# A change to a kernel

A Trainium2 kernel in Tile. Each change is traced through the code before it is run; then its result is given, and at the end why.

## The inputs

From the reference program:

~~~python
D_MODEL = 1024
BATCH = 1
SEQ = 2048
DEPTH = 1
D_MIX = 2 * D_MODEL
D_MLSTM = D_MIX // 2
NH_MLSTM = 8
DH_MLSTM = D_MLSTM // NH_MLSTM
MLSTM_CHUNK = 128
D_LRU = D_MIX - D_MLSTM
NB_LRU = 8
BS_LRU = D_LRU // NB_LRU
LRU_C = 8.0
CONV_W = 4
N_EXPERTS = 32
N_GROUPS = 8
EXPERTS_PER_GROUP = N_EXPERTS // N_GROUPS
TOP_K = 2
D_FF = D_MODEL // 2
MOE_BLOCK = 128
DEEPNORM_ALPHA = (2 * DEPTH) ** 0.25
DEEPNORM_BETA = (8 * DEPTH) ** -0.25
LN_EPS = 1e-5
N_IN = 4 * D_MLSTM + 2 * NH_MLSTM + 2 * D_LRU
IN_SPLITS = (2 * D_MLSTM, 3 * D_MLSTM, 4 * D_MLSTM, 4 * D_MLSTM + NH_MLSTM,
             4 * D_MLSTM + 2 * NH_MLSTM, 4 * D_MLSTM + 2 * NH_MLSTM + D_LRU)
kernel_name = "hymba_mlstm_rglru_deepnorm_grouped_moe"
~~~

The reference program's inputs, by name, type and shape:

~~~text
x: float32 [1, 2048, 1024]
c: float32 [1, 1024]
w_ada: float32 [1, 1024, 6144]
b_ada: float32 [1, 6144]
w_in: float32 [1, 1024, 6160]
b_in: float32 [1, 6160]
w_conv_m: float32 [1, 4, 2048]
b_conv_m: float32 [1, 2048]
mh_norm_g: float32 [1, 1024]
w_conv_r: float32 [1, 4, 1024]
b_conv_r: float32 [1, 1024]
w_a: float32 [1, 8, 128, 128]
b_a: float32 [1, 1024]
w_x: float32 [1, 8, 128, 128]
b_x: float32 [1, 1024]
lru_lambda: float32 [1, 1024]
lru_norm_g: float32 [1, 1024]
w_out: float32 [1, 2048, 1024]
w_router: float32 [1024, 32]
b_router: float32 [32]
w_gate: float32 [1, 32, 1024, 512]
w_up: float32 [1, 32, 1024, 512]
w_down: float32 [1, 32, 512, 1024]
ln_g: float32 [1, 2, 1024]
ln_b: float32 [1, 2, 1024]
~~~

## The kernel

This version passes the check below. Parts that the changes do not touch are left out, as marked.

~~~python
import math
import concourse.bass as bass
import concourse.tile as tile
from concourse import mybir
from concourse.masks import make_identity
F32 = mybir.dt.float32
F32R = mybir.dt.float32r
I32 = mybir.dt.int32
AF = mybir.ActivationFunctionType
ALU = mybir.AluOpType
PSUM = bass.MemoryType.PSUM
DRAM = bass.MemoryType.DRAM
P = 128
D = 1024
S = 2048
KD = D // P
NT = S // P
CH = 512
NCHUNK = S // CH
JC = CH // P
NH = 8
EPS = 1e-5
ALPHA = 2.0 ** 0.25
NE = 32
DFF = 512
BIG = 1e30
LROW = S // P * NE
GC0 = math.sqrt(2.0 / math.pi)
GC1 = GC0 * 0.044715
SQRT_DH = math.sqrt(128.0)
def bc(ap, shape):
    return ap.to_broadcast(shape)
class Slots:
    def __init__(self):
        self.n = 0
        self.pieces = {}
    def at(self, d, f):
        self.pieces.setdefault(self.n + d, []).append(f)
    def end(self):
        n = self.n
        self.n += 1
        for f in self.pieces.pop(n, []):
            f()
    def drain(self):
        while self.pieces:
            self.end()
def mixer_phase(tc, A, cn, y_dram, rows_dram, dec_dram, mods_dram):
# ... lines 48 to 57 left out
    with es:
        kp = es.enter_context(tc.tile_pool(name="kp", bufs=1, reuse_waits="tile"))
        sp = es.enter_context(tc.tile_pool(name="sp", bufs=4, reuse_waits="tile"))
        xp = es.enter_context(tc.tile_pool(name="xp", bufs=4, reuse_waits="tile"))
        ps = es.enter_context(tc.tile_pool(name="ps", bufs=1, space=PSUM, reuse_waits="tile"))
        start = tc.tile_pool(name="start", bufs=1, reuse_waits="tile")
        stp = start.__enter__()
        def mm(*a, **k):
            tc.keep_in_program_order(nc.tensor.matmul(*a, **k))
        def tpose(o, i, idn=ident):
            tc.keep_in_program_order(nc.tensor.transpose(o, i, idn))
        def X(shape=(P, D)):
            return xp.tile(list(shape), F32, tag="x", name="x")
        def T(tag, bufs=1, shape=(P, CH), dt=F32):
            return tp.tile(list(shape), dt, tag=tag, name=tag, bufs=bufs)
        def pacc():
            return ps.tile([P, CH], F32, tag="acc", name="acc", bufs=3)
        def ptr():
            return ps.tile([P, CH], F32, tag="tr", name="tr", bufs=2)
        stA = stp.tile([P, P], F32, name="stA")
# ... lines 78 to 83 left out
        def load_x(c):
            zt[c] = []
            for j in range(JC):
                x = X()
                r0 = c * CH + j * P
                nc.sync.dma_start(x, A["x"][0, r0:r0 + P, :])
                zt[c].append(x)
        def norm_x(c):
            for x in zt[c]:
                st = sp.tile([P, 2, 6], F32, tag="st", name="st")
                for i in range(2):
                    nc.vector.bn_stats(st[:, i, :], x[:, i * 512:(i + 1) * 512])
                mv = sp.tile([P, 2], F32, tag="mv", name="mv")
                nc.vector.bn_aggr(mv, st.rearrange("p a b -> p (a b)"))
                rs = sp.tile([P, 1], F32, tag="rs", name="rs")
                nc.vector.tensor_scalar(rs, mv[:, 1:2], EPS, None, ALU.add)
                nc.gpsimd.tensor_tensor(rs, rs, expm[:, 0:1], ALU.pow)
                nc.vector.tensor_scalar(x, x, mv[:, 0:1], rs, ALU.subtract, ALU.mult)
        load_x(0)
        wa_t = []
        for k in range(KD):
            wa = stp.tile([P, 2 * D], F32, tag="wa", name="wa", bufs=4)
            nc.sync.dma_start(wa, A["w_ada"][0, k * P:(k + 1) * P, 0:2 * D])
            wa_t.append(wa)
        stB = stp.tile([P, P], F32, name="stB")
# ... lines 109 to 114 left out
        colA = kp.tile([P, P], F32, name="colA")
        colB = kp.tile([P, P], F32, name="colB")
# ... lines 117 to 121 left out
        cc = kp.tile([P, KD], F32, name="cc")
        ch_ = sp.tile([P, KD], F32, tag="s8", name="ch_")
# ... lines 124 to 126 left out
        acc1 = stp.tile([P, 2 * D], F32, name="acc1")
        pm = kp.tile([P, 16], F32, name="pm")
# ... lines 129 to 142 left out
        sh1 = kp.tile([P, KD], F32, name="sh1")
        sc1 = kp.tile([P, KD], F32, name="sc1")
        nc.vector.tensor_add(sh1, pm[:, 0:8], colA[:, 104:112])
        nc.vector.scalar_tensor_tensor(sc1, pm[:, 8:16], 1.0, colA[:, 112:120], ALU.add, ALU.add)
        cwm = kp.tile([P, 64], F32, name="cwm")
        nc.vector.tensor_scalar(cwm, colA[:, 0:64], 0.5, None, ALU.mult)
        cbm = kp.tile([P, 16], F32, name="cbm")
        nc.vector.tensor_scalar(cbm, colB[:, 48:64], 0.5, None, ALU.mult)
        hbo = kp.tile([P, 8], F32, name="hbo")
# ... lines 152 to 154 left out
        hbg = kp.tile([P, 16], F32, name="hbg")
        nc.vector.tensor_scalar(hbg, colB[:, 72:88], 0.5, None, ALU.mult)
        def log1p_exp_neg_abs(x, z, p, w):
            nc.scalar.activation(z, x, AF.Abs)
            nc.scalar.activation(z, z, AF.Exp, scale=-1.0)
            nc.vector.tensor_scalar(p, z, 2.0, None, ALU.add)
            nc.vector.reciprocal(p, p)
            nc.vector.tensor_mul(z, z, p)
            nc.vector.tensor_mul(w, z, z)
            nc.vector.tensor_scalar(p, w, 1.0 / 17.0, None, ALU.mult)
            for q in (15, 13, 11, 9, 7, 5, 3):
                nc.vector.scalar_tensor_tensor(p, p, 1.0 / q, w, ALU.add, ALU.mult)
            nc.vector.scalar_tensor_tensor(z, p, 1.0, z, ALU.add, ALU.mult)
            nc.vector.tensor_scalar(z, z, 2.0, None, ALU.mult)
        lam = colA[:, 120:128]
        spz = kp.tile([P, 8], F32, name="spz")
        lp1 = sp.tile([P, 8], F32, tag="s8", name="lp1")
        lp2 = sp.tile([P, 8], F32, tag="s8", name="lp2")
# ... lines 173 to 175 left out
        sp2 = kp.tile([P, 8], F32, name="sp2")
        sp4 = kp.tile([P, 8], F32, name="sp4")
        nc.vector.tensor_scalar(sp2, spz, 2.0, None, ALU.mult)
        nc.vector.tensor_scalar(sp4, spz, -4.0, None, ALU.mult)
        cst = kp.tile([P, NH, 130], F32, name="cst")
        c4 = [None]
        hst = kp.tile([P, 8], F32, name="hst")
        halo = kp.tile([P, 24, 3], F32, name="halo")
# ... lines 184 to 186 left out
        for i in range(2):
            v_ = kp.tile([P, JC, 130], F32, name=f"vaug{i}")
            nc.gpsimd.memset(v_[:, :, 128:130], 1.0)
            vaug.append(v_)
        decb = kp.tile([P, 2, NH, JC], F32, name="decb")
        colsC = [kp.tile([P, JC, 24], F32, name=f"colsC{i}") for i in range(2)]
        gcar = kp.tile([NH, 1], F32, name="gcar")
        nc.gpsimd.memset(gcar, 0.0)
        bif = kp.tile([40, 1], F32, name="bif")
        nc.gpsimd.memset(bif, 0.0)
        stk = kp.tile([40, CH], F32, name="stk")
        nc.gpsimd.memset(stk, 0.0)
        wif = stp.tile([P, KD * 40], F32, name="wif").rearrange("p (k n) -> p k n", n=40)
        nc.gpsimd.memset(wif, 0.0)
        nc.sync.dma_start(wif[:, :, 0:8], w_in[:, 4096:4104].rearrange("(k p) n -> p k n", p=P))
        nc.sync.dma_start(wif[:, :, 32:40], w_in[:, 4104:4112].rearrange("(k p) n -> p k n", p=P))
        nc.sync.dma_start(bif[0:8], A["b_in"][0, 4096:4104].rearrange("(h o) -> h o", o=1))
        nc.sync.dma_start(bif[32:40], A["b_in"][0, 4104:4112].rearrange("(h o) -> h o", o=1))
        ifh = kp.tile([P, KD, 40], F32R, name="ifh")
        ifl = kp.tile([P, KD, 40], F32R, name="ifl")
        nc.scalar.activation(ifh, wif, AF.Copy)
        nc.vector.tensor_sub(ifl, wif, ifh.bitcast(F32))
        start.__exit__(None, None, None)
        tp = es.enter_context(tc.tile_pool(name="tp", bufs=1, reuse_waits="tile"))
        rp = es.enter_context(tc.tile_pool(name="rp", bufs=2, reuse_waits="tile"))
        wp = es.enter_context(tc.tile_pool(name="wp", bufs=5, reuse_waits="tile"))
        up = es.enter_context(tc.tile_pool(name="up", bufs=2, reuse_waits="tile"))
        uT = {}
        def emit_uT(c):
            uh = up.tile([P, KD, CH], F32R, tag="uh", name="uh")
            ul = up.tile([P, KD, CH], F32R, tag="ul", name="ul")
            uT[c] = (uh, ul)
            return [lambda ks=ks: emit_uT_k(c, ks) for ks in ((0, 1), (2, 3), (4, 5), (6, 7))]
        def emit_uT_k(c, ks):
            uh, ul = uT[c]
            for k in ks:
                t = ptr()
                for j in range(JC):
                    tpose(t[:, j * P:(j + 1) * P], zt[c][j][:, k * P:(k + 1) * P])
                u = T("th" if k % 2 else "y", 1 if k % 2 else 2)
                nc.scalar.activation(uh[:, k, :], t, AF.Identity, scale=sc1[:, k:k + 1], bias=sh1[:, k:k + 1])
                if c == 0 and k % 2 == 0:
                    nc.vector.tensor_scalar(u, t, sc1[:, k:k + 1], sh1[:, k:k + 1], ALU.mult, ALU.add)
                else:
                    nc.scalar.activation(u, t, AF.Identity, scale=sc1[:, k:k + 1], bias=sh1[:, k:k + 1])
                nc.vector.tensor_sub(ul[:, k, :], u, uh[:, k, :].bitcast(F32))
        LRU, HEAD = (4112, 5136), (0, 1024, 2048, 3072)
        order = [(LRU, 0), (LRU, 1), (HEAD, 0)] + [u for n in range(1, NH - 1) for u in ((HEAD, n), (LRU, n + 1))]
        order.append((HEAD, NH - 1))
        seq = [base + n * P for half in range(2) for bases, n in order for base in bases]
        wq = {}
        wstate = {"next": 0, "free": 5}
        def load_w(most=99):
            while wstate["free"] > 0 and wstate["next"] < min(len(seq), most):
                i = wstate["next"]
                col = seq[i]
                raw = rp.tile([P, KD, P], F32, tag="raw", name="raw")
                nc.sync.dma_start(raw, w_in[:, col:col + P].rearrange("(k p) n -> p k n", p=P))
                wh = wp.tile([P, KD, P], F32R, tag="wh", name="wh")
                wl = wp.tile([P, KD, P], F32R, tag="wl", name="wl")
                nc.scalar.activation(wh, raw, AF.Copy)
                nc.vector.tensor_sub(wl, raw, wh.bitcast(F32))
                wq[i] = (wh, wl)
                wstate["next"] += 1
                wstate["free"] -= 1
        def proj(wh, wl, c, m=P):
            uh, ul = uT[c]
            p = pacc()
            n = 0
            for k in range(KD):
                for a, b in ((wh, ul), (wh, uh), (wl, uh)):
                    mm(p[:m], a[:, k, :], b[:, k, :], start=(n == 0), stop=(n == 3 * KD - 1))
                    n += 1
            return p
        slots = Slots()
        at, end_slot = slots.at, slots.end
        def gates(c):
            p = proj(ifh, ifl, c, 40)
            ift = T("kw", 1)[0:40]
            nc.scalar.activation(ift, p[0:40], AF.Identity, bias=bif)
            cc_ = colsC[c % 2]
            r = {}
            def g1():
                t = ptr()[:, :JC * 40].rearrange("p (j n) -> p j n", n=40)
                for j in range(JC):
                    tpose(t[:, j, :], ift[:, j * P:(j + 1) * P], ident[:40, :40])
                r["i"] = t[:, :, 0:8]
                f = sp.tile([P, JC, NH], F32, tag="gf", name="gf", bufs=1)
                nc.vector.tensor_copy(f, t[:, :, 32:40])
                z, q, w = (sp.tile([P, JC, NH], F32, tag=x_, name=x_, bufs=1) for x_ in ("gz", "gq", "gw"))
                log1p_exp_neg_abs(f, z, q, w)
                nc.vector.scalar_tensor_tensor(f, f, 0.0, z, ALU.min, ALU.subtract)
                r["lf"] = f
            def g2():
                pb = ptr()[:, 480:480 + JC * NH].rearrange("p (j n) -> p j n", n=NH)
                mm(pb, tri, r["lf"], start=True, stop=True)
                ab = sp.tile([P, JC, 40], F32, tag="ab", name="ab", bufs=1)
                nc.vector.tensor_copy(ab[:, :, 8:40], bc(pb[:, :, None, :], [P, JC, 4, NH]))
                nc.vector.tensor_sub(ab[:, :, 0:8], r["i"], ab[:, :, 32:40])
                nc.vector.tensor_copy(cc_[:, :, 0:8], ab[:, :, 0:8])
                r["ab"] = ab
            def g3():
                t = ptr()
                for j in range(JC):
                    tpose(t[0:40, j * P:(j + 1) * P], r["ab"][:, j, :])
                a, b, g = T("cvq", 2)[0:NH], T("cvq", 2)[0:NH], T("v", 1)[0:NH]
                nc.scalar.activation(a, t[0:8], AF.Copy)
                nc.scalar.activation(b, t[32:40], AF.Copy)
                mp = sp.tile([NH, JC], F32, tag="mp", name="mp")
                nc.vector.tensor_copy(mp[:, 0:1], gcar)
                for j in range(JC):
                    js = slice(j * P, (j + 1) * P)
                    e_ = (j + 1) * P
                    nc.vector.tensor_tensor_scan(g[:, js], ones[0:NH], a[:, js], mp[:, j:j + 1], ALU.mult, ALU.max)
                    nxt = mp[:, j + 1:j + 2] if j < JC - 1 else gcar
                    nc.vector.tensor_add(nxt, g[:, e_ - 1:e_], b[:, e_ - 1:e_])
                g3_ = g.rearrange("h (j t) -> h j t", t=P)
                nc.sync.dma_start(rows_dram[0, :, c * CH:(c + 1) * CH], g)
                wi = T("y", 2)[0:NH]
                nc.vector.tensor_sub(wi.rearrange("h (j t) -> h j t", t=P), bc(mp[:, :, None], [NH, JC, P]), g3_)
                nc.scalar.activation(wi, wi, AF.Exp)
                nc.sync.dma_start(rows_dram[1, :, c * CH:(c + 1) * CH], wi)
                dc = sp.tile([NH, JC], F32, tag="dc", name="dc")
                nc.vector.tensor_sub(dc, mp, g[:, P - 1:CH:P])
                nc.scalar.activation(dc, dc, AF.Exp)
                nc.sync.dma_start(dec_dram[c], dc)
                nc.sync.dma_start(decb[:, c % 2], dec_dram[c:c + 1].to_broadcast([P, NH, JC]))
                nc.vector.tensor_sub(a.rearrange("h (j t) -> h j t", t=P),
                                     a.rearrange("h (j t) -> h j t", t=P), bc(g3_[:, :, P - 1:P], [NH, JC, P]))
                nc.scalar.activation(stk[0:8], a, AF.Exp)
                nc.vector.tensor_add(b, b, g)
                nc.scalar.activation(stk[32:40], b, AF.Exp, scale=-1.0)
            def g4():
                t = ptr()[:, :JC * 40].rearrange("p (j n) -> p j n", n=40)
                for j in range(JC):
                    tpose(t[:, j, :], stk[:, j * P:(j + 1) * P], ident[:40, :40])
                nc.vector.tensor_copy(cc_[:, :, 8:16], t[:, :, 0:8])
                nc.vector.tensor_scalar(cc_[:, :, 16:24], t[:, :, 32:40], SQRT_DH, None, ALU.mult)
            at(1, g1)
            at(3, g2)
            at(4, g3)
            at(6, g4)
            end_slot()
        def conv(x, w0, w1, w2, w3, bias, tag):
            y = T(tag, 2)
            nc.gpsimd.tensor_scalar(y, x[:, 0:CH], w0, bias, ALU.mult, ALU.add)
            for s_, w in ((1, w1), (2, w2), (3, w3)):
                op = nc.vector.scalar_tensor_tensor(y, x[:, s_:s_ + CH], w, y, ALU.mult, ALU.add)
            tc.keep_in_program_order(op)
            return y
        def evac_halo(p, hi, bias, tag):
            x = T(tag, 1, (P, CH + 4))
            nc.vector.tensor_copy(x[:, 0:3], halo[:, hi, :])
            nc.scalar.activation(x[:, 3:3 + CH], p, AF.Identity, bias=bias)
            nc.vector.tensor_copy(halo[:, hi, :], x[:, CH:CH + 3])
            return x
        def head(h, c, W):
            cc_ = colsC[c % 2]
            cs_ = slice(c * CH, (c + 1) * CH)
            va = vaug[c % 2]
            gB = T("gB", 2)
            nc.sync.dma_start(gB, rows_dram[0, h:h + 1, cs_].to_broadcast([P, CH]))
            wB = T("wB", 2)
            nc.sync.dma_start(wB, rows_dram[1, h:h + 1, cs_].to_broadcast([P, CH]))
            qk = {}
            for nm in ("q", "k"):
                p = proj(*W[nm][:2], c)
                W[nm][2]()
                n = h if nm == "q" else 8 + h
                xx = evac_halo(p, n, colB[:, n:n + 1], "x" + nm)
                y = conv(xx, cwm[:, n:n + 1], cwm[:, 16 + n:17 + n], cwm[:, 32 + n:33 + n],
                         cwm[:, 48 + n:49 + n], cbm[:, n:n + 1], "cv" + nm)
                th = T("th", 1)
                nc.scalar.activation(th, y, AF.Tanh)
                nc.vector.scalar_tensor_tensor(y, th, 1.0, y, ALU.add, ALU.mult)
                qk[nm] = y
                end_slot()
            q, k = qk["q"], qk["k"]
            for j in range(JC):
                js = slice(j * P, (j + 1) * P)
                nc.vector.scalar_tensor_tensor(gB[:, js], gB[:, js], cc_[:, j, h:h + 1], mask,
                                               ALU.subtract, ALU.max)
            nc.scalar.activation(gB, gB, AF.Exp, scale=-1.0)
            nc.gpsimd.tensor_mul(wB, wB, q)
            p = proj(*W["v"][:2], c)
            W["v"][2]()
            v = T("v", 1)
            nc.scalar.activation(v, p, AF.Identity, bias=colB[:, 16 + h:17 + h])
            end_slot()
            p = proj(*W["o"][:2], c)
            W["o"][2]()
            o = T("o", 2)
            nc.scalar.activation(o, p, AF.Tanh, scale=0.5, bias=hbo[:, h:h + 1])
            kw = T("kw", 1)
            cv = [T("cv%d" % j, 1, (P, 130)) for j in (1, 2, 3)]
            if c % 2 == 0:
                c4[0] = T("cv4", 1, (P, 130))
                cv = [cst[:, h, :]] + cv + [c4[0]]
            else:
                cv = [c4[0]] + cv + [cst[:, h, :]]
            hn = T("hn", 1)
            def p1():
                t = ptr()
                for j in range(JC):
                    tpose(t[:, j * P:(j + 1) * P], v[:, j * P:(j + 1) * P])
                nc.scalar.activation(va[:, :, 0:P], t.rearrange("p (j e) -> p j e", e=P), AF.Copy)
                t = ptr()
                for j in range(JC):
                    tpose(t[:, j * P:(j + 1) * P], k[:, j * P:(j + 1) * P])
                nc.vector.tensor_mul(kw.rearrange("p (j e) -> p j e", e=P), t.rearrange("p (j e) -> p j e", e=P),
                                     bc(cc_[:, :, 8 + h:9 + h], [P, JC, P]))
                sc = ps.tile([P, CH], F32, tag="sc", name="sc", bufs=1)
                for j in range(JC):
                    js = slice(j * P, (j + 1) * P)
                    mm(sc[:, js], k[:, js], q[:, js], start=True, stop=True)
                nc.vector.tensor_mul(gB, sc, gB)
            def p2():
                for pr in range(JC // 2):
                    cu = ps.tile([P, 2, 130], F32, tag="pair", name="pair", bufs=2)
                    for jj in range(2):
                        j = 2 * pr + jj
                        mm(cu[:, jj, 0:129], kw[:, j * P:(j + 1) * P], va[:, j, 0:129], start=True, stop=True)
                    for jj in range(2):
                        j = 2 * pr + jj
                        if c == 0 and j == 0:
                            nc.vector.tensor_copy(cv[1][:, 0:129], cu[:, jj, 0:129])
                        else:
                            nc.vector.scalar_tensor_tensor(cv[j + 1][:, 0:129], cv[j][:, 0:129],
                                                           decb[:, c % 2, h, j:j + 1], cu[:, jj, 0:129],
                                                           ALU.mult, ALU.add)
            def p3():
                for pr in range(JC // 2):
                    nm_ = ps.tile([P, 2, 130], F32, tag="pair", name="pair", bufs=2)
# ... lines 420 to 426 left out
                    mv = sp.tile([P, 2, 2], F32, tag="mv2", name="mv2")
                    for jj in range(2):
                        st = sp.tile([P, 6], F32, tag="st1", name="st1")
                        nc.vector.bn_stats(st, nm_[:, jj, 0:P])
                        nc.vector.bn_aggr(mv[:, jj, :], st)
                    dd = sp.tile([P, 2], F32, tag="dd", name="dd")
# ... lines 433 to 442 left out
            def p4():
                t = ptr()
                for j in range(JC):
                    tpose(t[:, j * P:(j + 1) * P], hn[:, j * P:(j + 1) * P])
                y = T("y", 2)
                nc.vector.scalar_tensor_tensor(y, o, 1.0, t, ALU.add, ALU.mult)
                nc.sync.dma_start(y_dram[h, :, cs_], y)
            at(0, p1)
            at(1, p2)
            at(2, p3)
            at(4, p4)
            end_slot()
        def lru(b, c, W):
# ... lines 456 to 467 left out
            nc.scalar.activation(g, p, AF.Identity, bias=colB[:, 40 + b:41 + b])
            g2 = T("l4", 1)
            nc.scalar.activation(g2, g, AF.Square)
            nc.gpsimd.tensor_scalar(g2, g2, GC1, GC0, ALU.mult, ALU.add)
            nc.vector.tensor_mul(g2, g2, g)
            nc.scalar.activation(g2, g2, AF.Tanh)
            nc.vector.scalar_tensor_tensor(g, g2, 1.0, g, ALU.add, ALU.mult)
            def q1():
                pr_ = pacc()
# ... lines 477 to 496 left out
            def q2():
                t1 = ptr()
                for j in range(JC):
                    tpose(t1[:, j * P:(j + 1) * P], g[:, j * P:(j + 1) * P])
                nc.scalar.activation(hn, t1, AF.Square)
                ss = sp.tile([P, JC], F32, tag="ss", name="ss")
                nc.vector.tensor_reduce(ss, hn.rearrange("p (j e) -> p j e", e=P), mybir.AxisListType.X, ALU.add)
                nc.vector.tensor_scalar(ss, ss, 1.0 / P, 4.0 * EPS, ALU.mult, ALU.add)
                nc.gpsimd.tensor_tensor(ss, ss, expm[:, 0:JC], ALU.pow)
                nc.vector.tensor_mul(hn.rearrange("p (j e) -> p j e", e=P), t1.rearrange("p (j e) -> p j e", e=P),
                                     bc(ss[:, :, None], [P, JC, P]))
            def q3():
                t2 = ptr()
                for j in range(JC):
                    tpose(t2[:, j * P:(j + 1) * P], hn[:, j * P:(j + 1) * P])
                y = T("y", 2)
                nc.scalar.activation(y, t2, AF.Copy)
                nc.sync.dma_start(y_dram[8 + b, :, c * CH:(c + 1) * CH], y)
            at(1, q1)
            at(4, q2)
            at(6, q3)
            end_slot()
        def ada_part(i):
            acc = X()
            was = {}
            def load(k):
                if k < KD:
                    was[k] = X()
                    nc.sync.dma_start(was[k], A["w_ada"][0, k * P:(k + 1) * P, (2 + i) * D:(3 + i) * D])
            def step(k):
                load(k + 2)
                wa = was.pop(k)
                if k == 0:
                    op = nc.vector.tensor_scalar(acc, wa, cc[:, 0:1], None, ALU.mult)
                else:
                    op = nc.vector.scalar_tensor_tensor(acc, wa, cc[:, k:k + 1], acc, ALU.mult, ALU.add)
                tc.keep_in_program_order(op)
            def row():
                row = X()[0:1]
                nc.sync.dma_start(row, A["b_ada"][:, (2 + i) * D:(3 + i) * D])
                for q in range(2):
                    p = pacc()
                    mm(p[0:1], ones[:, 0:1], acc[:, q * CH:(q + 1) * CH], start=True, stop=True)
                    nc.vector.tensor_add(row[:, q * CH:(q + 1) * CH], row[:, q * CH:(q + 1) * CH], p[0:1])
                if i == 2:
                    nc.vector.tensor_scalar(row, row, 1.0, None, ALU.add)
                nc.sync.dma_start(mods_dram[i:i + 1], row)
            load(0)
            load(1)
            for k in range(KD):
                at(k, lambda k=k: step(k))
            at(KD, row)
        for f in emit_uT(0):
            f()
# ... lines 551 to 555 left out
        def take(names, last):
            W = {}
            for nm in names:
                i = wi_[0]
                wi_[0] += 1
                def done():
                    if last[0]:
                        wstate["free"] += 1
                        load_w()
                W[nm] = (*wq.pop(i), done)
            return W
        def unit(f, idx, cs, names):
            last = [False]
            W = take(names, last)
            for n, c in enumerate(cs):
                last[0] = (n == len(cs) - 1)
                yield
                f(idx, c, W)
        for half in range(2):
            cs = (2 * half, 2 * half + 1)
            for q, f in enumerate(emit_uT(1) if half == 0 else ()):
                at(min(q + 1, 3), f)
            gates(cs[0])
            for q, f in enumerate(emit_uT(3) if half == 1 else ()):
                at(q, f)
            two = [unit(lru, n, cs, ("x", "g")) for n in range(2)]
            for u in two + two:
# ... lines 583 to 586 left out
            for n, (bases, i) in enumerate(order[2:]):
# ... lines 588 to 591 left out
                for k, _ in enumerate(units):
                    if half == 0 and n == len(order) - 3 and k == 1:
                        for q, f in enumerate(emit_uT(2)):
                            at(q, f)
                if half == 0 and n in (2, 4, 6, 8):
                    ada_part(n // 2 - 1)
# ... lines 598 to 604 left out
def out_phase(tc, A, cn, y_dram, mods_dram, z_dram, u2_dram, lists):
# ... lines 606 to 608 left out
    with ExitStack() as es:
        kp = es.enter_context(tc.tile_pool(name="kp2", bufs=1, reuse_waits="tile"))
        xp = es.enter_context(tc.tile_pool(name="xp2", bufs=3, reuse_waits="tile"))
        tp = es.enter_context(tc.tile_pool(name="tp2", bufs=2, reuse_waits="tile"))
        sp = es.enter_context(tc.tile_pool(name="sp2", bufs=2, reuse_waits="tile"))
        rp = es.enter_context(tc.tile_pool(name="rp2", bufs=2, reuse_waits="tile"))
        wob = es.enter_context(tc.tile_pool(name="wob", bufs=1, reuse_waits="tile"))
        woa = es.enter_context(tc.tile_pool(name="woa", bufs=1, reuse_waits="tile"))
        ps = es.enter_context(tc.tile_pool(name="ps2", bufs=2, space=PSUM, reuse_waits="tile"))
        slots = Slots()
        def mm(*a, **k):
            tc.keep_in_program_order(nc.tensor.matmul(*a, **k))
        def tpose(o, i, idn=ident):
            tc.keep_in_program_order(nc.tensor.transpose(o, i, idn))
        woh = [None] * 16
        wol = [None] * 16
        for m in range(16):
            pool = wob if m < 2 else woa
            woh[m] = pool.tile([P, D], F32R, name=f"woh{m}")
            wol[m] = pool.tile([P, D], F32R, name=f"wol{m}")
        order = list(range(15, -1, -1))
        def X(name):
            return xp.tile([P, D], F32, tag="x", name=name)
        def load_wo(m):
            raw = X("raw")
            nc.sync.dma_start(raw, A["w_out"][0, m * P:(m + 1) * P, :])
            nc.scalar.activation(woh[m], raw, AF.Copy, scale=gcol[:, m:m + 1])
            nc.vector.scalar_tensor_tensor(wol[m], raw, gcol[:, m:m + 1], woh[m].bitcast(F32),
                                           ALU.mult, ALU.subtract)
        ysp = {}
        def load_y(t):
            hs = {}
            for q in (1, 0):
                raw = rp.tile([P, 8, P], F32, tag="yr", name="yr", bufs=2)
                nc.sync.dma_start(raw, y_dram[8 * q:8 * q + 8, :, t * P:(t + 1) * P].rearrange("k p t -> p k t"))
                h = rp.tile([P, 8, P], F32R, tag="yh", name="yh", bufs=3)
                lo = rp.tile([P, 8, P], F32R, tag="yl", name="yl", bufs=3)
                nc.scalar.activation(h, raw, AF.Copy)
                nc.vector.tensor_sub(lo, raw, h.bitcast(F32))
                hs[q] = (h, lo)
            ysp[t] = hs
# ... lines 650 to 655 left out
        for nm, src in (("g1", mods_dram[0:1]), ("sh2", mods_dram[1:2]), ("sc2", mods_dram[2:3]),
                        ("lg", A["ln_g"][0, 0:1]), ("lb", A["ln_b"][0, 0:1])):
            rowt[nm] = kp.tile([P, D], F32, name="row_" + nm)
# ... lines 659 to 661 left out
        wr = kp.tile([P, KD, NE], F32, name="wr")
        brow = kp.tile([P, NE], F32, name="brow")
        nc.sync.dma_start(wr, A["w_router"].rearrange("(k p) n -> p k n", p=P))
        nc.sync.dma_start(brow, A["b_router"].rearrange("(o n) -> o n", o=1).to_broadcast([P, NE]))
        it8 = kp.tile([P, 8], F32, name="it8")
        it32 = kp.tile([P, NE], F32, name="it32")
        nc.gpsimd.iota(it8, pattern=[[1, 8]], base=0, channel_multiplier=0, allow_small_or_imprecise_dtypes=True)
        nc.gpsimd.iota(it32, pattern=[[1, NE]], base=0, channel_multiplier=0, allow_small_or_imprecise_dtypes=True)
        it8b = kp.tile([P, 8], F32, name="it8b")
        it32b = kp.tile([P, NE], F32, name="it32b")
        nc.vector.tensor_scalar(it8b, it8, 64.0, None, ALU.add)
        nc.vector.tensor_scalar(it32b, it32, 64.0, None, ALU.add)
        macc = kp.tile([P, NE], F32, name="macc")
        nc.gpsimd.memset(macc, -1.0 / P)
        src = kp.tile([P, NT, 2, 2], F32, name="src")
        nc.gpsimd.iota(src[:, :, :, 0], pattern=[[P, NT], [0, 2]], base=-S, channel_multiplier=1,
                       allow_small_or_imprecise_dtypes=True)
        def rstd(mv, eps):
            rs = sp.tile([P, 1], F32, tag="rs", name="rs")
            nc.vector.tensor_scalar(rs, mv[:, 1:2], eps, None, ALU.add)
            nc.gpsimd.tensor_tensor(rs, rs, expm[:, 0:1], ALU.pow)
            return rs
        def stats(x, eps):
            st = sp.tile([P, 2, 6], F32, tag="st", name="st")
            for i in range(2):
                nc.vector.bn_stats(st[:, i, :], x[:, i * 512:(i + 1) * 512])
            mv = sp.tile([P, 2], F32, tag="mv", name="mv")
            nc.vector.bn_aggr(mv, st.rearrange("p a b -> p (a b)"))
            return mv, rstd(mv, eps)
        def project(t):
            x = X("x")
            nc.sync.dma_start(x, A["x"][0, t * P:(t + 1) * P, :])
            po = [ps.tile([P, CH], F32, tag=f"po{n}", name=f"po{n}", bufs=2) for n in range(2)]
# ... lines 695 to 720 left out
            r = {}
            slots.at(3, lambda: route1(t, u, r))
            slots.at(4, lambda: route2(t, r))
            slots.at(5, lambda: route3(t, r))
            slots.at(7, lambda: route4(t, r))
            slots.end()
        def route1(t, u, r):
            uT = tp.tile([P, KD, P], F32, tag="u2T", name="u2T", bufs=2)
            for q in range(2):
                pt = ps.tile([P, CH], F32, tag="tr", name="tr", bufs=2)
                for k in range(4):
                    kk = 4 * q + k
                    tpose(pt[:, k * P:(k + 1) * P], u[:, kk * P:(kk + 1) * P])
                nc.scalar.activation(uT[:, 4 * q:4 * q + 4, :], pt.rearrange("p (k t) -> p k t", t=P), AF.Copy)
            r["uT"] = uT
        def route2(t, r):
            pr = ps.tile([P, CH], F32, tag="rt", name="rt", bufs=2)
            for k in range(KD):
                mm(pr[:, 0:NE], r["uT"][:, k, :], wr[:, k, :], start=(k == 0), stop=(k == KD - 1))
            aff = sp.tile([P, NE], F32, tag="aff", name="aff")
            nc.scalar.activation(aff, pr[:, 0:NE], AF.Sigmoid)
            r["pr"], r["aff"] = pr, aff
        def route3(t, r):
            aff = r["aff"]
            sel = sp.tile([P, NE], F32, tag="sel", name="sel")
            nc.vector.tensor_add(sel, aff, brow)
            v = sel.rearrange("p (g b) -> p g b", b=2)
            hi = sp.tile([P, 16], F32, tag="hi", name="hi")
            lo = sp.tile([P, 16], F32, tag="lo", name="lo")
# ... lines 750 to 753 left out
            gs = sp.tile([P, 8], F32, tag="gs", name="gs")
            g2 = sp.tile([P, 8], F32, tag="g2", name="g2")
            g3 = sp.tile([P, 8], F32, tag="g3", name="g3")
            nc.vector.tensor_max(gs, h2[:, :, 0], h2[:, :, 1])
            nc.vector.tensor_tensor(g2, h2[:, :, 0], h2[:, :, 1], ALU.min)
            nc.vector.tensor_max(g3, l2[:, :, 0], l2[:, :, 1])
            nc.vector.tensor_max(g2, g2, g3)
            nc.vector.tensor_add(gs, gs, g2)
            def first(vals, n, it, itb, tag, m=None):
                if m is None:
                    m = sp.tile([P, 1], F32, tag="m" + tag, name="m" + tag)
                c = sp.tile([P, n], F32, tag="c" + tag, name="c" + tag)
                nc.vector.tensor_reduce(m, vals, mybir.AxisListType.X, ALU.max)
                nc.vector.tensor_scalar(c, vals, m, -64.0, ALU.is_ge, ALU.mult)
                nc.vector.tensor_add(c, c, itb)
                nc.vector.tensor_reduce(m, c, mybir.AxisListType.X, ALU.min)
                nc.vector.tensor_scalar(c, it, m, None, ALU.is_equal)
                return c
# ... lines 772 to 775 left out
            places = sp.tile([P, 2], F32, tag="places", name="places")
# ... lines 777 to 779 left out
            M = sp.tile([P, NE], F32, tag="M", name="M")
            nc.vector.tensor_add(M, o1, o2)
            r["M"], r["o"], r["i"] = M, (o1, o2), places
            gt = sp.tile([P, 2], F32, tag="gt", name="gt")
            tmp = sp.tile([P, NE], F32, tag="tmp", name="tmp")
# ... lines 785 to 787 left out
            den = sp.tile([P, 1], F32, tag="den", name="den")
# ... lines 789 to 791 left out
        def route4(t, r):
# ... lines 793 to 795 left out
            q = sp.tile([P, 2], F32, tag="q", name="q")
            for j, o in enumerate(r["o"]):
                tmp = sp.tile([P, NE], F32, tag="tmp", name="tmp")
# ... lines 799 to 801 left out
            qi = sp.tile([P, 2], I32, tag="qi", name="qi")
            nc.vector.tensor_copy(qi, q)
            nc.vector.tensor_scalar(qi, qi, P - 1, None, ALU.bitwise_and)
            lo = sp.tile([P, 2], F32, tag="qlo", name="qlo")
            nc.vector.tensor_copy(lo, qi)
            ri = sp.tile([P, 2], I32, tag="ri", name="ri")
# ... lines 808 to 814 left out
        zero = tp.tile([P, D], F32, tag="u2T", name="zero", bufs=2)
# ... lines 816 to 824 left out
        pc = ps.tile([P, CH], F32, tag="rt", name="rt", bufs=2)
        mm(pc[:, 0:NE], ones, macc, start=True, stop=True)
        nc.vector.tensor_scalar(cn["cnt"], pc[:, 0:NE], 1.0, None, ALU.add)
def moe_phase(tc, A, cn, u2_dram, lists, z_dram, mods_dram, nstat=4):
    nc = tc.nc
    ident, cnt = cn["ident"], cn["cnt"]
    SPL, LATE = 15, 9
    RAW, AHEAD = 39 - 2 * SPL, SPL - 12
    order = [4 * (i % 8) + i // 8 for i in range(NE)]
    from contextlib import ExitStack
    with ExitStack() as es:
        tp = es.enter_context(tc.tile_pool(name="tp3", bufs=1, reuse_waits="tile"))
        sp = es.enter_context(tc.tile_pool(name="sp3", bufs=1, reuse_waits="tile"))
        wp = es.enter_context(tc.tile_pool(name="wp3", bufs=SPL, reuse_waits="tile"))
        ps = es.enter_context(tc.tile_pool(name="ps3", bufs=3, space=PSUM, reuse_waits="tile"))
        keep = tc.keep_in_program_order
        def mm(*a, **k):
            keep(nc.tensor.matmul(*a, **k))
        def tpose(o, i, idn=ident):
            keep(nc.tensor.transpose(o, i, idn))
        def copy(o, i, scale=1.0):
            keep(nc.scalar.activation(o, i, AF.Copy, scale=scale))
        def sub(o, a, b):
            keep(nc.vector.tensor_sub(o, a, b))
# ... lines 849 to 851 left out
        def load(upto):
            while nload[0] < min(upto, 12 * NE):
                e, i = divmod(nload[0], 12)
                e = order[e]
                t = wp.tile([P, D], F32, tag="raw", name="raw", bufs=RAW)
# ... lines 857 to 864 left out
        def high(e, *ks):
            if e < NE:
                for i in ks:
                    i += 12 * e
                    h = wp.tile([P, D], F32R, tag="wh", name="wh", bufs=SPL)
                    copy(h, raws[i])
                    ws[i] = [h]
        def low(e, *ks):
            if e < NE:
                for i in ks:
                    i += 12 * e
                    lo = wp.tile([P, D], F32R, tag="wl", name="wl", bufs=SPL)
                    sub(lo, raws.pop(i), ws[i][0].bitcast(F32))
                    ws[i].append(lo)
                    load(i + 1 + RAW)
        NB = nstat * NE
        spare = sp.tile([P, 1], F32, name="spare")
        nc.gpsimd.iota(spare, pattern=[[0, 1]], base=S, channel_multiplier=1, allow_small_or_imprecise_dtypes=True)
        def entries(src, n, tag):
            ls = []
            for j in range(2):
                l = sp.tile([P, n, 2], F32, tag=f"l{j}" + tag, name=f"l{j}")
                (nc.sync, nc.scalar)[j].dma_start(l, src(j))
                ls.append(l)
            nc.vector.tensor_add(ls[0], ls[0], ls[1])
            rows = sp.tile([P, 2, n], I32, tag="rows" + tag, name="rows")
            nc.vector.tensor_scalar(rows[:, 1, :], ls[0][:, :, 0], spare, None, ALU.add)
            nc.vector.tensor_scalar(rows[:, 0, :], rows[:, 1, :], S - 1, None, ALU.bitwise_and)
            return rows, ls[0][:, :, 1]
        lv = [ls.rearrange("(p f) c -> p f c", p=P) for ls in lists]
        rows_b, gate_b = entries(lambda j: lv[j][:, 0:NB, :], NB, "")
        nblk = sp.tile([P, NE], I32, name="nblk", bufs=1)
        nc.vector.tensor_scalar(nblk, cnt, P - 1, None, ALU.add)
        nc.vector.tensor_scalar(nblk, nblk, 7, None, ALU.arith_shift_right)
        g2row = tp.tile([P, D], F32, name="g2row")
        nc.sync.dma_start(g2row, mods_dram[3:4].to_broadcast([P, D]))
        def gather(row, xg):
            keep(nc.gpsimd.indirect_dma_start(out=xg, out_offset=None, in_=u2_dram,
                                              in_offset=bass.IndirectOffsetOnAxis(ap=row, axis=0)))
            return xg
        def fetch(e, b, xg, v=""):
            i = b * NE + e
            return (gate_b[:, i:i + 1], rows_b[:, 1, i:i + 1]), gather(rows_b[:, 0, i:i + 1], xg), v
        def fetch_at(i, xg):
            rows, gate = entries(lambda j: lv[j][:, bass.ds(i, 1), :], 1, "d")
            return (gate, rows[:, 1, :]), gather(rows[:, 0, :], xg), "i"
        def turn(f):
            at, xg, v = f
            xh = tp.tile([P, KD, P], F32R, tag="xh" + v, name="xh", bufs=1)
            xl = tp.tile([P, KD, P], F32R, tag="xl" + v, name="xl", bufs=1)
            pts = {}
            def step(q):
                pt = ps.tile([P, CH], F32, tag="tr", name="tr", bufs=3)
                for k in range(4):
                    kk = 4 * q + k
                    tpose(pt[:, k * P:(k + 1) * P], xg[:, kk * P:(kk + 1) * P])
                pts[q] = pt.rearrange("p (k t) -> p k t", t=P)
            def out(q):
                k4 = slice(4 * q, 4 * q + 4)
                copy(xh[:, k4, :], pts[q])
                sub(xl[:, k4, :], pts[q], xh[:, k4, :].bitcast(F32))
            return (at, xh, xl), step, out
        def turned(f):
            t, step, out = turn(f)
            step(0)
            step(1)
            out(0)
            out(1)
            return t
        def block(e, f, nxt=None, first=False):
# ... lines 935 to 937 left out
            def ffn(pp, i0, c, n, ks=range(KD)):
                a, b = parts[n]
                for k in ks:
                    w = ws[12 * e + i0 + k // 2][b]
                    mm(pp[:, 0:c.stop - c.start], a[:, k, :], w[:, (k % 2) * DFF + c.start:(k % 2) * DFF + c.stop],
                       start=(n == 0 and k == 0), stop=(n == 2 and k == KD - 1))
            def hid(q):
                keep(nc.vector.tensor_mul(th[:, qs[q]], th[:, qs[q]], pu[q][:, 0:DFF // 2]))
            def hid_t(q):
                for k in range(qs[q].start, qs[q].stop, P):
                    tpose(pth[:, k:k + P], th[:, k:k + P])
                copy(hh[:, qs[q]], pth[:, qs[q]])
                sub(hl[:, qs[q]], pth[:, qs[q]], hh[:, qs[q]].bitcast(F32))
            def down(k):
                dh, dl = ws[12 * e + 8 + k]
                ks = slice(k * P, (k + 1) * P)
                for a, b in ((hh, dh), (hh, dl), (hl, dh)):
                    for n in range(2):
                        mm(pd[n], a[:, ks], b[:, n * CH:(n + 1) * CH], start=(k == 0 and b is dh and a is hh),
                           stop=(k == 3 and a is hl))
            th = tp.tile([P, DFF], F32, tag="th", name="th")
            hh = tp.tile([P, DFF], F32R, tag="hh", name="hh")
            hl = tp.tile([P, DFF], F32R, tag="hl", name="hl")
# ... lines 961 to 964 left out
            pg, *pu = (lambda: [ps.tile([P, CH], F32, tag=t, name="pgu", bufs=n) for t, n in tags])()
# ... lines 966 to 977 left out
            pth = ps.tile([P, CH], F32, tag="tr", name="tr", bufs=3)
# ... lines 979 to 987 left out
            pd = [ps.tile([P, CH], F32, tag="pd", name="pd", bufs=2) for _ in range(2)]
# ... lines 989 to 1005 left out
            yo = tp.tile([P, D], F32, tag="yo" if first else "yoi", name="yo")
# ... lines 1007 to 1013 left out
        def narrow(e, f):
            (gate, row), xg, v = f
            H = P // 2
            lo, hi = slice(0, H), slice(H, P)
            x2 = tp.tile([P, KD, P], F32R, tag="xh" + v, name="x2", bufs=1)
            part = tp.tile([P, D], F32, tag="xl" + v, name="part", bufs=1)[lo]
            gate2 = sp.tile([P, 1], F32, tag="gate2", name="gate2")
            copy(gate2[hi], gate[lo])
            def split(o, pt):
                copy(o[:, :, lo], pt)
                sub(o[:, :, hi], pt, o[:, :, lo].bitcast(F32))
            for k4 in (slice(0, 4), slice(4, 8)):
                pt = ps.tile([P, CH], F32, tag="tr", name="tr", bufs=3)[:, 0:4 * H]
# ... lines 1027 to 1030 left out
            def ffn(pp, i0, c, mid=None):
                for k in range(KD):
                    if mid and k == 4:
                        mid()
                    for b in range(2):
                        w = ws[12 * e + i0 + k // 2][b]
                        mm(pp[:, 0:c.stop - c.start], x2[:, k, :], w[:, (k % 2) * DFF + c.start:(k % 2) * DFF + c.stop],
                           start=(k + b == 0), stop=(k + b == KD))
            def fold(o, pp, w):
                copy(w, pp[hi])
                keep(nc.vector.tensor_add(o, pp[lo], w))
            th = tp.tile([P, DFF], F32, tag="th", name="th")[lo]
            h2 = tp.tile([P, 4, P], F32R, tag="hh", name="h2")
            cs = slice(0, DFF // 2), slice(DFF // 2, DFF)
            pd = [ps.tile([P, CH], F32, tag="pd", name="pd", bufs=2) for _ in range(2)]
            def hid_t(q):
                pt = ps.tile([P, CH], F32, tag="tr", name="tr", bufs=3)
                for k in range(2):
                    c = (2 * q + k) * P
                    tpose(pt[:, k * H:(k + 1) * H], th[:, c:c + P], ident[lo, lo])
                split(h2[:, 2 * q:2 * q + 2, :], pt[:, 0:P].rearrange("p (k t) -> p k t", t=H))
            def down(k):
                for b in range(2):
                    for n in range(2):
                        mm(pd[n], h2[:, k, :], ws[12 * e + 8 + k][b][:, n * CH:(n + 1) * CH],
                           start=(k + b == 0), stop=(k + b == 4))
            for q, c in enumerate(cs):
                pg = ps.tile([P, CH], F32, tag="gui", name="pg", bufs=1)
                pu = ps.tile([P, CH], F32, tag="tr", name="pu", bufs=3)
# ... lines 1060 to 1070 left out
            yo = tp.tile([P, D], F32, tag="yoi", name="yo")[lo]
# ... lines 1072 to 1076 left out
        def store(o):
            yo, row, scale = o
            if scale:
                keep(nc.gpsimd.tensor_mul(yo, yo, g2row[0:yo.shape[0]]))
            keep(nc.gpsimd.indirect_dma_start(out=z_dram, out_offset=bass.IndirectOffsetOnAxis(ap=row, axis=0),
                                              in_=yo, in_offset=None, compute_op=ALU.add))
        def rows_tile(v=""):
            return tp.tile([P, D], F32, tag="xg" + v, name="xg", bufs=2 if v else 1)
# ... lines 1085 to 1094 left out
            def both():
                f = fetch(order[i + 2], 0, xn) if i + 2 < NE else None
                store(o)
                return f
# ... lines 1099 to 1120 left out
def last_phase(tc, A, cn, z_dram, out):
# ... lines 1122 to 1124 left out
    with ExitStack() as es:
        kp = es.enter_context(tc.tile_pool(name="kp4", bufs=1, reuse_waits="tile"))
        tp = es.enter_context(tc.tile_pool(name="tp4", bufs=6, reuse_waits="tile"))
        sp = es.enter_context(tc.tile_pool(name="sp4", bufs=4, reuse_waits="tile"))
        rowt = {}
        for nm, src in (("lg", A["ln_g"][0, 1:2]), ("lb", A["ln_b"][0, 1:2])):
            rowt[nm] = kp.tile([P, D], F32, name="row_" + nm)
            nc.sync.dma_start(rowt[nm], src.to_broadcast([P, D]))
        for t in range(NT):
            ts = slice(t * P, (t + 1) * P)
            x = tp.tile([P, D], F32, tag="x", name="x")
            nc.sync.dma_start(x, z_dram[ts, :])
            nmu = sp.tile([P, 1], F32, tag="nmu", name="nmu")
            ss = sp.tile([P, 1], F32, tag="ss", name="ss")
            junk = tp.tile([P, D], F32, tag="junk", name="junk", bufs=2)
            nc.scalar.activation(junk, x, AF.Copy, scale=-1.0 / D, accum_out=nmu)
            junk = tp.tile([P, D], F32, tag="junk", name="junk", bufs=2)
            nc.scalar.activation(junk, x, AF.Square, bias=nmu, accum_out=ss)
            rs = sp.tile([P, 1], F32, tag="rs", name="rs")
# ... lines 1144 to 1148 left out
def program(tc, A, out):
    from contextlib import ExitStack
    with ExitStack() as es:
        cp = es.enter_context(tc.tile_pool(name="cp", bufs=1, reuse_waits="tile"))
        dp = es.enter_context(tc.tile_pool(name="dp", bufs=1, space=DRAM))
        cn = consts(tc, cp)
        y_dram = dp.tile([16, P, S], F32, name="y_dram")
        rows_dram = dp.tile([2, NH, S], F32, name="rows_dram")
        dec_dram = dp.tile([NCHUNK, NH, JC], F32, name="dec_dram")
        mods_dram = dp.tile([4, D], F32, name="mods_dram")
        z_dram = dp.tile([S + P, D], F32, name="z_dram")
        u2_dram = dp.tile([S, D], F32, name="u2_dram")
        lists = [dp.tile([P * LROW, 2], F32, name=f"list{j}") for j in range(2)]
# ... lines 1162 to 1165 left out
def consts(tc, cp):
    nc = tc.nc
    cn = {}
    ident = cp.tile([P, P], F32, name="ident")
    make_identity(nc, ident)
    ones = cp.tile([P, P], F32, name="ones")
    nc.gpsimd.memset(ones, 1.0)
    mask = cp.tile([P, P], F32, name="mask")
# ... lines 1174 to 1176 left out
    tri = cp.tile([P, P], F32, name="tri")
# ... lines 1178 to 1180 left out
    mhalf = cp.tile([P, 8], F32, name="mhalf")
    nc.gpsimd.memset(mhalf, -0.5)
    tiny = cp.tile([P, 1], F32, name="tiny")
    nc.gpsimd.memset(tiny, 1e-34)
    cn["gcol"] = cp.tile([P, 16], F32, name="gcol")
    cn["cnt"] = cp.tile([P, NE], I32, name="cnt")
    cn.update(ident=ident, ones=ones, mask=mask, mhalf=mhalf, tiny=tiny)
    return cn
_INS = ["x", "c", "w_ada", "b_ada", "w_in", "b_in", "w_conv_m", "b_conv_m", "mh_norm_g", "w_conv_r", "b_conv_r",
        "w_a", "b_a", "w_x", "b_x", "lru_lambda", "lru_norm_g", "w_out", "w_router", "b_router",
        "w_gate", "w_up", "w_down", "ln_g", "ln_b"]
def kernel(**inputs):
# ... lines 1193 to 1197 left out
    for name in _INS:
        a = np.ascontiguousarray(inputs[name])
        arrays[f"in_{name}_dram"] = a
        A[name] = nc.dram_tensor(f"in_{name}_dram", a.shape, mybir.dt.from_np(a.dtype), kind="ExternalInput").ap()
    out = nc.dram_tensor("out_0_dram", (1, S, D), F32, kind="ExternalOutput").ap()
# ... lines 1203 to 1207 left out
~~~

## The check

Each version is built for the chip and then run in the instruction-level simulator with its race detector on. The run must end, and the outputs must be finite and agree with the reference within bounds. A version can fail by a data race, a semaphore race, a deadlock, NaN or inf, wrong values, a read of memory that it has not written, or a refusal by the build. The simulator fills memory that was never written with NaN and refuses most reads of bytes that still belong to an earlier tile. Tile gives a tile its slot at its first write; tiles of one tag take their slots in the order in which the code first writes them, while other ready work may be reordered; a deadlock over slots is found when the kernel is built.

## Change 1, to the kernel above

~~~diff
--- before.py
+++ after.py
@@ -323,9 +323,9 @@
                 nc.vector.tensor_copy(cc_[:, :, 8:16], t[:, :, 0:8])
                 nc.vector.tensor_scalar(cc_[:, :, 16:24], t[:, :, 32:40], SQRT_DH, None, ALU.mult)
             at(1, g1)
-            at(3, g2)
-            at(4, g3)
-            at(6, g4)
+            at(4, g2)
+            at(5, g3)
+            at(7, g4)
             end_slot()
         def conv(x, w0, w1, w2, w3, bias, tag):
             y = T(tag, 2)
~~~

### Trace

1. The diff has one hunk, in `gates(c)`. `at(3, g2)` becomes `at(4, g2)`, `at(4, g3)` becomes `at(5, g3)`, and `at(6, g4)` becomes `at(7, g4)`. `at(1, g1)` stays. No shape, index or operand changes. The emission place changes for g2 (PSUM tag `tr`, tiles `ab`, `colsC`), g3 (`tr`, two `cvq`, one `v`, one `y`, `rows_dram`, `dec_dram`, `decb`, `stk`) and g4 (`tr`, `colsC`).

2. Slot arithmetic. `at` files under `self.n + d`; `end` takes n, increments it, then runs pieces n. With `gates(c)` called at slot s, g1 runs at the end of s+1. Formerly g2, g3, g4 ran at the ends of s+3, s+4, s+6; now they run at s+4, s+5, s+7.

3. Does the longer hold of g1's PSUM tile starve `tr` (bufs=2)? `r["i"] = t[:, :, 0:8]` is read in g2 by `tensor_sub(ab[:, :, 0:8], r["i"], ...)`. Slots come from a free pool, so the other `tr` slot can serve each short-lived transpose tile in turn, including `pb` in g2. In half 1 `emit_uT(3)` pieces 0 to 2 fall between, and each of their tiles is released by reads inside its own piece. No cycle arises there.

4. Do chunk c0's consumers still find their data? With `gates(c0)` at slot 0, g3 is at 5 and g4 at 7. The lru calls fill the slots before the first head. In half 1, `emit_uT(3)` is registered after `gates` ends, so its pieces run at slots 1, 2, 3, 4. `gates(c3)` projects from `uT[3]`, so it cannot precede slot 5. Two lru calls of two projections each (`("x", "g")`) at two slots each give exactly slots 1 to 4.

5. The driver lines for `two + two` and part of lru are left out. The printed generator yields before its first `f`, so two passes over `two` prime both and run both for c0. That places `gates(c1)` at slot 5, lru for c1 at 6 to 9, and `order[2:]`, starting with `(HEAD, 0)`, at 10. This placement is inferred, though the uT deadline fits it.

6. Place g3(c1). Formerly 5+4 = 9: emitted before the first head. Now 5+5 = 10: emitted by the `end_slot()` that closes head(0, c0)'s q projection. g4(c1) moves from 11 to 12; p1 of that head is at slot 13, the end of the o projection (q 10, k 11, v 12, o 13).

7. What is live in tag `cvq` at slot 10? The head has just run `conv(..., "cv" + nm)` with `y = T(tag, 2)`: q holds one of two slots. Its later readers are `nc.gpsimd.tensor_mul(wB, wB, q)` and p1's `mm(sc[:, js], k[:, js], q[:, js], ...)`. So q is not released before p1 at slot 13.

8. g3 then writes `a, b, g = T("cvq", 2)[0:NH], T("cvq", 2)[0:NH], T("v", 1)[0:NH]`. At most one `cvq` slot is left: a takes it. The write of b, `nc.scalar.activation(b, t[32:40], AF.Copy)`, needs a or q released.

9. Can a be released first? Scan j=0 uses `gcar` and needs no b. Scan j=1 reads a with initial `mp[:, 1:2]`, written by `tensor_add(nxt, g[:, e_ - 1:e_], b[:, e_ - 1:e_])`. That needs b. So a's remaining reads wait on b.

10. Can q be released first? Its last reads are p1's score matmuls, issued through `mm`, which keeps TensorE in program order. Ahead of them on that order stand g4(c1)'s `tpose(t[:, j, :], stk[:, j * P:(j + 1) * P], ...)` at slot 12. `stk[32:40]` comes from `activation(stk[32:40], b, ...)`, after `tensor_add(b, b, g)`. So q's release waits on b. TensorE completes matmuls in program order, as the Trainium skill's TensorE page states, and no reordering lifts a score matmul above g4.

11. A second cycle needs no g4. Tag `v` has one slot, and g3's g precedes the head's `v = T("v", 1)`. g is freed only after reads that need b; p1 transposes v before its score matmuls. Hence q waits on v, v on g, g on b, b on q.

12. Check the old place: at slot 9 no head q existed. a and b could take both `cvq` slots; g3 could finish and release them before the head's conv wrote q. The one-slot shift therefore creates the cycle.

13. Remaining places: g4's colsC writes at slot 12 still precede head(0, c1) at 14 or later, and `rows_dram` for c1 is written at 10, before that head's read. Neither yields a data fault.

14. Weighing: the `cvq` cycle holds on every schedule with `gates(c1)` at slot 5 and would be met when slots are assigned during the build. The reservation is the omitted driver lines. The forecast is a slot deadlock.

Verdict before the run: it deadlocks (chance of passing: 10 in 100).

### Result

The version deadlocked.

~~~text
DeadlockException: Deadlock detected!
Tile wh_1382 (needed by I-1384, InstActivation from kernel.py::247) is waiting for a slot of tag 'wh' (without tag= or offset=, a tile's tag is its name) of pool 'wp' (bufs=5); all of that tag's slots are held by wh_1071, wh_417, wh_864, wh_942, wh_992.
Tile raw_1529 (needed by I-1530, InstDMACopy from kernel.py::244) is waiting for a slot of tag 'raw' (without tag= or offset=, a tile's tag is its name) of pool 'rp' (bufs=2); all of that tag's slots are held by raw_1380, raw_1433.
Tile cvq_1145 (needed by I-1148, InstActivation from kernel.py::294) is waiting for a slot of tag 'cvq' (without tag= or offset=, a tile's tag is its name) of pool 'tp' (bufs=2); all of that tag's slots are held by cvq_1123, cvq_1144.
Tile wab_2782 (needed by I-2783, InstDMACopy from kernel.py::457) is waiting for a slot of tag 'wab' (without tag= or offset=, a tile's tag is its name) of pool 'tp' (bufs=2); all of that tag's slots are held by wab_2063, wab_2184.
Tile xq_1630 (needed by I-1631, InstTensorCopy from kernel.py::339) is waiting for a slot of tag 'xq' (without tag= or offset=, a tile's tag is its name) of pool 'tp' (bufs=1); all of that tag's slots are held by xq_1386.
Tile xk_1677 (needed by I-1678, InstTensorCopy from kernel.py::339) is waiting for a slot of tag 'xk' (without tag= or offset=, a tile's tag is its name) of pool 'tp' (bufs=1); all of that tag's slots are held by xk_1439.
Tile v_1272 (needed by I-1273, InstActivation from kernel.py::374) is waiting for a slot of tag 'v' (without tag= or offset=, a tile's tag is its name) of pool 'tp' (bufs=1); all of that tag's slots are held by v_1146.
If the tiles on a line above must be live at the same time, raise bufs= for their tag or give some of them another tag.
  line 1203, in kernel: with tile.TileContext(nc) as tc:
~~~

## Trying a fix

Steps 6 to 11 found this fault: `cvq_1145` is b, `I-1148` its `activation` write, `cvq_1123` the head's q, `cvq_1144` a, and `v_1272` is step 11's waiting v. Only the `g3` line causes it, so g3 must return before the first head.

~~~diff
--- before.py
+++ after.py
@@ -325,5 +325,5 @@
             at(1, g1)
             at(4, g2)
-            at(5, g3)
+            at(4, g3)
             at(7, g4)
             end_slot()
~~~

For c1, g3 returns to slot 9, before the head writes q, so a and b can hold both `cvq` slots and finish. g2 is registered first in that slot and supplies `ab`. g4 remains at slot 12, before head(0, c1) at 14. The delayed g2 holds one `tr` slot longer while the other rotates. The main risk is a second deadlock that the first one hid, possibly in half 1; it seems small. Chance of passing: 88 in 100.

The patched version passed the check.

The run confirms that returning g3 alone ends the deadlock, with `g2` and `g4` kept later; the patched version was not run on a chip. It cures the fault and gives up `g3`'s shift. "must return before the first head" is too strong: the message also offers more slots or another tag. Slots 9, 12 and 14 rest on left-out driver and lru lines. No other printed place calls for mending.

## Why change 1 failed

The rule, as the message shows it, is that a tile whose tag has no free slot waits until one is released. A piece therefore cannot wait for a holder whose last read itself waits on that piece's output. Before the change, likely by one slot, g3 came ahead of the first head's q and v, so neither held nor queued for what g3 needed.

On a chip. The build stops while the instructions are being ordered, so no program exists and nothing reaches a chip.

The trace in hindsight. The forecast was right, by the real cause. Steps 7 to 10 decided it, and the message bears out the second cycle of step 11. Step 5 rested on left-out driver and lru lines; the held tiles fit step 6's placement of g3 after the first head's q, settling that doubt as far as the order matters. Step 3's question about `tr` is answered too: no `tr` tile is listed as waiting, and the patched version passes with `at(4, g2)`.

To carry over. When a deferred piece moves by even one slot, list which tags it allocates and which long-lived tiles of those tags the new neighbours already hold. Then, if no slot is left, check whether the holder's last read waits, through data, queue order or another slot, on the piece's own output.
